# A change to a kernel

A Trainium2 kernel in raw Bass for eight cores. Each change is traced through the code before it is run; then its result is given, and at the end why.

## The reference

~~~python
import math
import jax, jax.numpy as jnp
from jax import lax
import numpy as np
D_MODEL = 1024
BATCH = 8
SEQ = 2048
DEPTH = 1
DEC_BATCH = 128
DEC_SEQ = 8
PAST_LEN = 16384
PAGE_SIZE = 128
D_MIX = D_MODEL
D_REC = D_MIX // 2
D_CONV = D_MIX - D_REC
H_REC = 4
DK = D_REC // H_REC
DV = D_REC // H_REC
CONV_W = 3
D_FF = 4 * D_MODEL
CHUNK = 64
N_MOD = 6
N_IN = 4 * D_REC + 3 * D_CONV
SPLITS = (D_REC, 2 * D_REC, 3 * D_REC, 4 * D_REC,
          4 * D_REC + D_CONV, 4 * D_REC + 2 * D_CONV)
EPS = 1e-6
kernel_name = "hymba_hgrn2_shortconv_adaln_step"
def rms_norm(x):
    xf = x.astype(jnp.float32)
    y = xf * lax.rsqrt(jnp.mean(xf * xf, axis=-1, keepdims=True) + EPS)
    return y.astype(x.dtype)
def hgrn2_chunked(q, k, logf, v, s0):
    b, l, h, dk = q.shape
    dv = v.shape[-1]
    c = math.gcd(l, CHUNK)
    n = l // c
    f32 = jnp.float32
    q = q.astype(f32).reshape(b, n, c, h, dk)
    k = k.astype(f32).reshape(b, n, c, h, dk)
    logf = logf.astype(f32).reshape(b, n, c, h, dk)
    v = v.astype(f32).reshape(b, n, c, h, dv)
    cum = jnp.cumsum(logf, axis=2)
    last = cum[:, :, -1:]
    q_dec = q * jnp.exp(cum)
    k_dec = k * jnp.exp(-cum)
    scores = jnp.einsum("bntHk,bnsHk->bnHts", q_dec, k_dec)
    causal = jnp.tril(jnp.ones((c, c), dtype=bool))
    scores = jnp.where(causal, scores, 0.0)
    o_intra = jnp.einsum("bnHts,bnsHv->bntHv", scores, v)
    k_end = k * jnp.exp(last - cum)
    upd = jnp.einsum("bnsHk,bnsHv->nbHkv", k_end, v)
    decay = jnp.exp(last[:, :, 0]).transpose(1, 0, 2, 3)
    def step(s, inp):
        d, u = inp
        return d[..., None] * s + u, s
    s_fin, s_prev = lax.scan(step, s0.astype(f32), (decay, upd))
    o_inter = jnp.einsum("bntHk,nbHkv->bntHv", q_dec, s_prev)
    o = (o_intra + o_inter).reshape(b, l, h, dv)
    return o, s_fin
def short_conv(u, buf, w):
    l = u.shape[1]
    full = jnp.concatenate([buf.astype(u.dtype), u], axis=1)
    y = w[0] * full[:, 0:l]
    for j in range(1, CONV_W):
        y = y + w[j] * full[:, j:j + l]
    return y, full[:, -(CONV_W - 1):]
def hybrid_layer(x, c, s_rec, s_conv, lb, w_ada, b_ada, w_in, w_conv, g_onorm,
                 w_out, w_up, w_down):
    bsz, l, _ = x.shape
    mod = jax.nn.silu(c) @ w_ada + b_ada
    sh1, sc1, g1, sh2, sc2, g2 = jnp.split(mod[:, None, :], N_MOD, axis=-1)
    h = rms_norm(x) * (1 + sc1) + sh1
    proj = h @ w_in
    q, fz, i, g, gb, gc, hv = jnp.split(proj, SPLITS, axis=-1)
    fz32 = fz.astype(jnp.float32).reshape(bsz, l, H_REC, DK)
    lb_h = lb.reshape(H_REC, DK)
    logf = jnp.log(lb_h + (1.0 - lb_h) * jax.nn.sigmoid(fz32))
    k = (1.0 - lb_h) * jax.nn.sigmoid(-fz32)
    o_rec, s_rec_new = hgrn2_chunked(q.reshape(bsz, l, H_REC, DK), k, logf,
                                     i.reshape(bsz, l, H_REC, DV), s_rec)
    o_rec = o_rec * lax.rsqrt(jnp.mean(o_rec * o_rec, axis=-1, keepdims=True) + EPS)
    o_rec = (o_rec.reshape(bsz, l, D_REC) * g_onorm).astype(x.dtype) * jax.nn.silu(g)
    y_conv, s_conv_new = short_conv(gc * hv, s_conv, w_conv)
    o_conv = gb * y_conv
    mix = jnp.concatenate([o_rec, o_conv], axis=-1) @ w_out
    x = x + g1 * mix
    h2 = rms_norm(x) * (1 + sc2) + sh2
    x = x + g2 * (jnp.square(jax.nn.relu(h2 @ w_up)) @ w_down)
    return x, s_rec_new.astype(s_rec.dtype), s_conv_new.astype(s_conv.dtype)
def setup_inputs(seed: int = 0) -> dict:
    key = jax.random.key(seed)
    ks = jax.random.split(key, 16)
    f32 = jnp.float32
    nrm = lambda k, shp, s: jax.random.normal(k, shp, f32) * s
    return {
        "x_prompt": nrm(ks[0], (BATCH, SEQ, D_MODEL), 1.0),
        "x_sample": nrm(ks[1], (DEC_BATCH, DEC_SEQ, D_MODEL), 1.0),
        "state_rec": nrm(ks[2], (DEPTH, DEC_BATCH, H_REC, DK, DV), 1.0),
        "state_conv": nrm(ks[3], (DEPTH, DEC_BATCH, CONV_W - 1, D_CONV), 1.0),
        "c_prompt": nrm(ks[4], (BATCH, D_MODEL), 1.0),
        "c_sample": nrm(ks[5], (DEC_BATCH, D_MODEL), 1.0),
        "lower_bounds": nrm(ks[6], (DEPTH + 1, D_REC), 0.1),
        "w_ada": nrm(ks[7], (DEPTH, D_MODEL, N_MOD * D_MODEL), 0.5 * D_MODEL ** -0.5),
        "b_ada": nrm(ks[8], (DEPTH, N_MOD * D_MODEL), 0.02),
        "w_in": nrm(ks[9], (DEPTH, D_MODEL, N_IN), D_MODEL ** -0.5),
        "w_conv": nrm(ks[10], (DEPTH, CONV_W, D_CONV), CONV_W ** -0.5),
        "g_onorm": 1.0 + nrm(ks[11], (DEPTH, D_REC), 0.02),
        "w_out": nrm(ks[12], (DEPTH, D_MIX, D_MODEL), D_MIX ** -0.5),
        "w_up": nrm(ks[13], (DEPTH, D_MODEL, D_FF), D_MODEL ** -0.5),
        "w_down": nrm(ks[14], (DEPTH, D_FF, D_MODEL), D_FF ** -0.5),
        "g_final": 1.0 + nrm(ks[15], (D_MODEL,), 0.02),
    }
def reference(x_prompt, x_sample, state_rec, state_conv, c_prompt, c_sample,
              lower_bounds, w_ada, b_ada, w_in, w_conv, g_onorm, w_out, w_up,
              w_down, g_final):
    lbs = jnp.cumsum(jax.nn.softmax(lower_bounds.astype(jnp.float32), axis=0), axis=0)
    xp, xs = x_prompt, x_sample
    rec_p, conv_p, rec_s, conv_s = [], [], [], []
    for layer in range(DEPTH):
        wl = (w_ada[layer], b_ada[layer], w_in[layer], w_conv[layer], g_onorm[layer],
              w_out[layer], w_up[layer], w_down[layer])
        s_rec0 = jnp.zeros((xp.shape[0], H_REC, DK, DV), state_rec.dtype)
        s_conv0 = jnp.zeros((xp.shape[0], CONV_W - 1, D_CONV), state_conv.dtype)
        xp, sr_p, sc_p = hybrid_layer(xp, c_prompt, s_rec0, s_conv0, lbs[layer], *wl)
        xs, sr_s, sc_s = hybrid_layer(xs, c_sample, state_rec[layer], state_conv[layer],
                                      lbs[layer], *wl)
        rec_p.append(sr_p)
        conv_p.append(sc_p)
        rec_s.append(sr_s)
        conv_s.append(sc_s)
    y_prompt = rms_norm(xp) * g_final
    y_sample = rms_norm(xs) * g_final
    new_rec_prompt = jnp.stack(rec_p)
    new_conv_prompt = jnp.stack(conv_p)
    new_rec_sample = jnp.stack(rec_s)
    new_conv_sample = jnp.stack(conv_s)
    return (y_prompt, y_sample, new_rec_prompt, new_conv_prompt, new_rec_sample, new_conv_sample)
~~~

## The kernel

This version passes the check below. Parts that the changes do not touch are left out, as marked.

~~~python
import heapq
import math
from contextlib import ExitStack
import numpy as np
import concourse.bass as bass
import concourse.mybir as mybir
from concourse.ap import AP
from concourse.bass_utils import run_bass_kernel_spmd
F32 = mybir.dt.float32
BF16 = mybir.dt.bfloat16
ALU = mybir.AluOpType
AF = mybir.ActivationFunctionType
EPS = 1e-6
NCORES = 8
CR8, CSL, NCF = 0, 16, 33
CI, CM64, CM8, NCD, CO, CS64, CS8, NCB_ = 0, 128, 256, 384, 384, 512, 1024, 1536
ENGS = ["pe", "act", "dve", "pool", "sp"]
class Buf:
    __slots__ = ("name", "w", "r", "rng", "group", "ov", "dram", "sub", "old")
    def __init__(self, name, rng=None, group=None):
        self.name = name
        self.w = None
        self.r = []
        self.rng = rng
        self.group = group
        self.ov = None
        self.sub = {}
        self.old = []
    def renew(self):
        self.r, self.sub, self.old = [], {}, [o for o in self.all() if o is not None]
    def all(self):
        return self.old + [self.w] + self.r + [o for w, r in self.sub.values() for o in [w] + r]
# ... lines 33 to 35 left out
class Prog:
    DMA_BW = 330.0
    HW_SHARE = 0.15
    SWDGE_DEPTH = 6
    LAT = {"pe": 200.0, "act": 180.0, "dve": 180.0, "pool": 200.0, "sp": 60.0}
    OWN = 190.0
    PE_SLACK = 300.0
    DMA_SLACK = 4000.0
    POOL_SLACK = 3000.0
    BANKS = ["B%d" % i for i in range(8)]
    CAPS = {"G": (2, 4), "M": (1, 2), "N": (0, 1), "U": (2, 3), "O": (1, 2), "D": (0, 1), "P": (0, 2), "X": (0, 8), "Y": (0, 1)}
    FIFO = "PXUN"
    def __init__(self, nc):
        self.nc = nc
        self.ops = []
        self.bufs = {}
        self.chans = {}
        self.base = 0
        self.swdge = []
        self.tenants = []
        self.vb_of = {}
    def bank(self, cls):
        k = len(self.tenants)
        name = "%s~%d" % (cls, k)
        self.bufs[name] = Buf(name)
        self.tenants.append((cls, name))
        self.vb_of[name] = k
        return k, name
    def buf(self, name, rng=None, group=None):
        assert name not in self.bufs, name
        x = self.bufs[name] = Buf(name, rng, group)
        return x
    def b(self, name):
        x = self.bufs.get(name)
        if x is None:
            x = self.bufs[name] = Buf(name)
        return x
    def overlaps(self, x):
        if x.ov is None:
            x.ov = []
            if x.rng is not None:
                for y in self.bufs.values():
                    if y is not x and y.rng is not None and y.rng[0] < x.rng[1] and x.rng[0] < y.rng[1]:
                        if x.group is None or x.group != y.group:
                            x.ov.append(y)
        return x.ov
    def op(self, eng, fn, r=(), w=(), cost=100.0, dma=None, prio=None):
        o = Op()
        o.eng, o.fn, o.cost, o.dma = eng, fn, cost, dma
        o.idx = len(self.ops)
        o.prio = self.base + o.idx if prio is None else prio
        o.signal = False
# ... lines 88 to 91 left out
        def add(d, raw):
            if d is None or d is o:
                return
            preds[d.idx] = preds.get(d.idx, False) or raw
        for x, s in reads:
            if s:
                add(x.sub[s][0] if s in x.sub and x.sub[s][0] is not None else x.w, True)
            else:
                add(x.w, True)
# ... lines 101 to 116 left out
        o.chan = None
        if dma is not None and eng == "pool":
            if len(self.swdge) >= self.SWDGE_DEPTH:
                o.preds.append((self.swdge[-self.SWDGE_DEPTH], True))
            self.swdge.append(o)
        if dma is not None:
            key = eng + ((":in:" + writes[0][0].name) if (writes and (writes[0][0].rng is not None or not reads)) else (":out:" + reads[0][0].name))
            o.chan = key
            self.chans.setdefault(key, 0)
# ... lines 126 to 132 left out
        for x, s in reads:
            if (x, s) not in writes and (x, "") not in writes:
                if s:
                    x.sub.setdefault(s, (None, []))[1].append(o)
# ... lines 137 to 140 left out
    def schedule(self):
        ops = self.ops
        succ = [[] for _ in ops]
        for o in ops:
            o.nleft = len(o.preds)
            o.est = 0.0
            for d, raw in o.preds:
# ... lines 148 to 153 left out
        ev = []
        left = [0] * len(self.tenants)
        members = [[] for _ in self.tenants]
        for o in ops:
            for v in o.vbs:
                left[v] += 1
                members[v].append(o)
        home = [None] * len(self.tenants)
        idle = list(self.BANKS)
        count = {c: 0 for c in self.CAPS}
        turn = {c: [v for v in reversed(range(len(self.tenants))) if self.tenants[v][0] == c] for c in self.CAPS}
        last_in = {}
        follow = []
        def room(o):
            for v in o.vbs:
                if home[v] is None:
                    c = self.tenants[v][0]
                    if c in self.FIFO and v != turn[c][len(turn[c]) - 1]:
                        return False
                    spare = len(idle) - sum(max(0, min(lo - count[k], len(turn[k]))) for k, (lo, hi) in self.CAPS.items() if k != c)
                    if count[c] >= self.CAPS[c][1] or (spare <= 0 if count[c] >= self.CAPS[c][0] else not idle):
                        return False
            return True
        def settle(o):
            for v in o.vbs:
                if home[v] is None:
                    home[v] = idle.pop(0)
                    turn[self.tenants[v][0]].remove(v)
                    count[self.tenants[v][0]] += 1
                    for d in members[last_in[home[v]]] if home[v] in last_in else ():
                        follow.append((o.idx, d.idx))
                    last_in[home[v]] = v
        S = {"seq": 0, "tq": 0.0, "win": 0, "wbusy": 0.0, "cold": True}
        def push(t, kind, o):
            S["seq"] += 1
            heapq.heappush(ev, (t, S["seq"], kind, o))
        def rates():
            hw = [k for k in ("sp", "act") if queue[k]]
            if queue["pool"]:
                r = {k: self.HW_SHARE / len(hw) for k in hw}
                r["pool"] = 1.0 - (self.HW_SHARE if hw else 0.0)
                return r
            return {k: 1.0 / len(hw) for k in hw}
        def next_fluid():
            r = rates()
            return S["tq"] + min(queue[k][0][1] / v for k, v in r.items()) if r else None
        def advance(to):
            while S["tq"] < to - 1e-9:
                r = rates()
                if not r:
                    S["tq"] = to
                    return
                step = min(min(queue[k][0][1] / v for k, v in r.items()), to - S["tq"])
                S["tq"] += step
                for k, v in r.items():
                    queue[k][0][1] -= v * step
                for k in r:
                    if queue[k][0][1] <= 1e-6:
# ... lines 212 to 214 left out
            def roll(to):
                while (S["win"] + 1) * 3413.0 <= to:
                    S["cold"] = S["wbusy"] < 0.5 * 3413.0
                    S["wbusy"] = 0.0
                    S["win"] += 1
# ... lines 220 to 229 left out
        def start(e, now):
            if busy[e]:
                return
            while late[e] and late[e][0][0] <= now + 1e-6:
                o = heapq.heappop(late[e])[2]
                heapq.heappush(ready[e], (o.prio, o.idx, o))
# ... lines 236 to 256 left out
        def finish(o, now):
# ... lines 258 to 261 left out
            for q in succ[o.idx]:
                if q.dma is not None and q.eng == "pool" and o.dma is None:
                    x = now + self.LAT[o.eng] + self.POOL_SLACK
                elif o.dma is not None:
# ... lines 266 to 281 left out
        while True:
            nf = next_fluid()
            if not ev and nf is None:
                break
            if not ev or (nf is not None and nf < ev[0][0]):
                advance(nf + 1e-9)
                continue
# ... lines 289 to 306 left out
            else:
                start(o.eng, t)
        stuck = {self.tenants[v][1]: left[v] for v in range(len(home)) if home[v] is not None and left[v] > 0}
        assert sum(len(v) for v in order.values()) == len(ops), ("banks held", stuck, len(idle))
        self.model_end = end
        return home, {e: [o.idx for o in order[e]] for e in ENGS}, follow
    def ordered(self, plan):
        for i, d in plan[2]:
            self.ops[i].preds.append((self.ops[d], False))
        return {e: [self.ops[i] for i in plan[1][e]] for e in ENGS}
    def emit(self, plan):
# ... lines 318 to 328 left out
        emitted = set()
        total = len(self.ops)
        while len(emitted) < total:
            moved = False
            for e in ENGS:
                while ptr[e] < len(order[e]):
                    o = order[e][ptr[e]]
                    if any(d.idx not in emitted for d, _ in o.preds):
# ... lines 337 to 339 left out
                    for d, raw in sorted(o.preds, key=lambda x: -pos[x[0].idx]):
                        if d.chan is not None:
                            key, val = d.chan, d.chn
                        else:
                            if d.eng == e and o.chan is None and e == "pe":
                                continue
                            key, val = d.eng, pos[d.idx] + 1
# ... lines 347 to 350 left out
                    for key in list(need):
                        val, d = need[key]
                        if any(k2 != key and d2.snap.get(key, 0) >= val for k2, (v2, d2) in need.items()):
                            del need[key]
                    for key, (val, d) in need.items():
# ... lines 356 to 372 left out
        with ExitStack() as es:
            esem = {e: es.enter_context(nc.semaphore("sem_" + e)) for e in ["pe", "act", "dve", "pool"]}
            csem = {}
            for i, c in enumerate(self.chans):
                csem[c] = es.enter_context(nc.semaphore("ch%d" % i))
# ... lines 378 to 400 left out
            def _(t):
                run("pe", t)
            @block.scalar
            def _(t):
                run("act", t)
            @block.vector
            def _(t):
                run("dve", t)
            @block.gpsimd
            def _(t):
                run("pool", t)
            @block.sync
            def _(t):
                run("sp", t)
def nfree(ap):
    n = 1
    for d in ap.shape[1:]:
        n *= d
    return n
def build_program():
    return assemble(assemble(None))
def assemble(plan):
    nc = bass.Bass("TRN2", target_bir_lowering=False)
    def din(name, shape):
        return nc.dram_tensor(name, shape, F32, kind="ExternalInput").ap()
    def dout(name, shape):
        return nc.dram_tensor(name, shape, F32, kind="ExternalOutput").ap()
# ... lines 428 to 435 left out
    x1_d = nc.dram_tensor("x1", [17, 128, 1024], F32, kind="Internal").ap()
    rows_d = nc.dram_tensor("rows", [2, 51, 1024], BF16, kind="Internal").ap()
    kv_d = nc.dram_tensor("kvs", [2, 128, 512], BF16, kind="Internal").ap()
    P = Prog(nc)
    es = ExitStack()
    es.enter_context(nc.allow_non_contiguous_dma(reason="small one-time strided vector loads / state rows"))
    def mm(specs, r, w, prio=None):
        specs = list(specs)
        def fn(e):
            ins = None
            for (o_, l_, r_, st, sp_) in specs:
                ins = e.matmul(o_, lhsT=l_, rhs=r_, start=st, stop=sp_, skip_group_check=True)
            return ins
        c = sum(max(nfree(s[2]) * 0.4167 + 2.5, 25.0) for s in specs)
        return P.op("pe", fn, r, w, c, prio=prio)
    def tr(specs, r, w, prio=None):
        specs = list(specs)
        def fn(e):
            ins = None
            for (o_, i_, id_) in specs:
                ins = e.transpose(out=o_, in_=i_, identity=id_)
            return ins
        return P.op("pe", fn, r, w, 56.0 * len(specs), prio=prio)
    def act(out, in_, func, r, w, scale=None, bias=None, accum=None, prio=None):
        kw = {}
# ... lines 461 to 471 left out
    def vec_cost(eng, ap, mode):
        n = nfree(ap)
        return (75.0 + n * 1.042 / mode) if eng == "dve" else (100.0 + n * 2.3)
    def tt(eng, out, in0, in1, op, r, w, prio=None, mode=1.0):
        return P.op(eng, lambda e: e.tensor_tensor(out=out, in0=in0, in1=in1, op=op), r, w, vec_cost(eng, out, mode), prio=prio)
    def ts(eng, out, in0, s1, s2, op0, op1, r, w, prio=None, mode=2.0):
        if op1 is None:
            f = lambda e: e.tensor_scalar(out=out, in0=in0, scalar1=s1, scalar2=None, op0=op0)
        else:
            f = lambda e: e.tensor_scalar(out=out, in0=in0, scalar1=s1, scalar2=s2, op0=op0, op1=op1)
        return P.op(eng, f, r, w, vec_cost(eng, out, mode), prio=prio)
    def stt(out, in0, scalar, in1, op0, op1, r, w, prio=None):
        return P.op("dve", lambda e: e.scalar_tensor_tensor(out=out, in0=in0, scalar=scalar, in1=in1, op0=op0, op1=op1),
                    r, w, vec_cost("dve", out, 1.0) + 45.0, prio=prio)
    def scan(out, d0, d1, r, w, prio=None):
        return P.op("dve", lambda e: e.tensor_tensor_scan(out=out, data0=d0, data1=d1, initial=0.0, op0=ALU.mult, op1=ALU.add),
                    r, w, vec_cost("dve", out, 0.5), prio=prio)
    def copy(eng, out, in_, r, w, prio=None):
        if eng == "act":
            return act(out, in_, AF.Copy, r, w, prio=prio)
        return P.op(eng, lambda e: e.tensor_copy(out=out, in_=in_), r, w, vec_cost(eng, out, 1.0), prio=prio)
    def memset(eng, ap, val, w):
        return P.op(eng, lambda e: e.memset(ap, val), [], w, 200.0)
    def dma(eng, out, in_, r, w, nbytes, prio=None, after=()):
        c = {"pool": 1000.0, "sp": 600.0, "act": 100.0}[eng]
        o = P.op(eng, lambda e: e.dma_start(out=out, in_=in_), r, w, c, dma=float(nbytes), prio=prio)
        o.preds += [(d, True) for d in after]
        return o
    at = {"p": 0}
    top = {"m": 0}
    def place(name, shape, dt=F32, offset=None):
        n = 1
        for d in shape[1:]:
            n *= d
        size = n * (4 if dt == F32 else 2)
        size = (size + 31) // 32 * 32
        if offset is None:
            offset = at["p"]
            at["p"] += size
        t = nc.alloc_sbuf_tensor_at(name, shape, dt, offset=SB0 + offset)
        return t, (offset, offset + size)
    def one(name, shape, dt=F32, offset=None):
        t, rg = place(name, shape, dt, offset)
        P.buf(name, rg)
        return t
    SB0 = (nc.sbuf_base + 63) // 64 * 64
    SBN = nc.sbuf_usable_end - SB0
    class Ring:
        def __init__(self, name, n, shape, dt=F32, offset=None):
            self.t, self.names, self.i = [], [], 0
            for k in range(n):
                t, rg = place("%s%d" % (name, k), shape, dt, offset)
                if offset is not None:
                    offset = rg[1]
                P.buf("%s%d" % (name, k), rg)
                self.t.append(t)
                self.names.append("%s%d" % (name, k))
            self.end = rg[1]
        def take(self):
            k = self.i % len(self.t)
            self.i += 1
            P.bufs[self.names[k]].renew()
            return self.t[k], self.names[k]
# ... lines 535 to 552 left out
    def mix_slot(i, offset=None):
        t, rg = place("mix%d" % i, [128, 8, 256], BF16, offset)
        for j in range(8):
            P.buf("mix%d_%d" % (i, j), (rg[0] + j * 512, rg[0] + (j + 1) * 512))
        mix.append(t)
# ... lines 558 to 580 left out
    WX = Ring("WX", 4, [128, 512], F32, offset=u0 + 16384)
# ... lines 582 to 598 left out
    WR = Ring("W", 9, [128, 512])
    class View(Ring):
        def __init__(self, items):
            self.t, self.names, self.i = [x[0] for x in items], [x[1] for x in items], 0
    wall = list(zip(WR.t, WR.names)) + list(zip(WX.t, WX.names))
    NBR = View(wall[0:2]); WT = View(wall[2:5]); WF = View(wall[5:9]); ER = View(wall[9:13])
# ... lines 605 to 607 left out
    xnR = Ring("xn", 2, [128, 1024])
    xrR = Ring("xr", 3, [128, 1024])
    xG = at["p"]
    Gp = one("Gp", [128, 1024]); Gs = one("Gs", [128, 1024])
    SR = Ring("S", 2, [128, 512], F32, offset=xG + 4096)
# ... lines 613 to 638 left out
    PSB = {n_: nc.alloc_psum_tensor(n_, [128, 512], F32) for n_ in Prog.BANKS}
    class Banks:
        def __init__(self, cls):
            self.cls = cls
        def take(self):
            k, n = P.bank(self.cls)
            return PSB[plan[0][k] if plan else "B0"], n
    GA, MR, NR, UR, OR, DR, PR, GB, YB = (Banks(c) for c in "GMNUODPXY")
# ... lines 647 to 649 left out
    def load_ada(j):
        t, n = (ada0R if j < 4 else adaR).take()
        ada_slot[j] = (t, n)
        dma("pool", flat(t), wada_d[j], [], [n], MB2)
    def load_in(j):
        dma("pool", flat(win[j]), win_d[j], [], [win_n[j]], MB2)
    def load_states():
        for q in range(2):
            dma("pool", flat(St[q]), srec_d[:, q * 4096:(q + 1) * 4096], [], [St_n[q]], MB2)
    def load_out(j):
        dma("pool", flat(wout[j]), wout_d[j], [], [wout_n[j]], MB2)
    def load_up(j):
        dma("pool", flat(wup[j]), wup_d[j], [], [wup_n[j]], MB2)
    def load_dn(j, after=()):
        dma("pool", flat(wdn[j]), wdn_d[j], [], [wdn_n[j]], MB2, after=after)
# ... lines 665 to 699 left out
    def gate_rows(bi, g, half, dst, dst_n):
# ... lines 701 to 718 left out
        dma("sp", rows_d[g][:, half * 512:(half + 1) * 512], dst, [dst_n], ["rows%d_%d" % (g, half)], 51 * 1024)
    def fetch_rows(g, buf):
        x, xn = buf
        v = x[:].bitcast(BF16)[0:51, 0:1024]
        dma("sp", v, rows_d[g], ["rows%d_0" % g, "rows%d_1" % g], [xn], 51 * 2048)
        return v, xn
    def spread(buf):
        x, xn = buf
        v = x[:].bitcast(BF16)[0:51, 0:128]
        copy("dve", v.rearrange("p (s t) -> p s t", t=8), selb[0:51, 1:17].unsqueeze(2).to_broadcast([51, 16, 8]), ["selb"], [xn])
        return v, xn
    def select(row, row_n, half, banks, sel=None):
        G, gn = (Gs, "Gs") if sel else (Gp, "Gp")
        bank, bn = banks.take()
        lhs, ln_ = sel if sel else (selb[0:51, 0:1].to_broadcast([51, 128]), "selb")
        mm([(bank[:, :], lhs, row, True, True)], [ln_, row_n], [bn])
        copy("act", G[:, half * 512:(half + 1) * 512], bank[:, :], [bn], ["%s#%d" % (gn, half)])
    def rstd(src, src_n, junk, junk_n):
        s_, sn = stR.take()
        act(junk, src, AF.Square, [src_n], [junk_n, sn], accum=s_[:])
        act(s_[:], s_[:], AF.Ln, [sn], [sn], scale=1.0 / 1024, bias=EPS)
        act(s_[:], s_[:], AF.Exp, [sn], [sn], scale=-0.5)
        return s_, sn
    def fetch(src_d, rdeps, ring=None, eng="act"):
        x, xn = (ring or xnR).take()
        dma(eng, x[:], src_d, rdeps, [xn], 128 * 4096)
        return x, xn
    def normed(src_d, rdeps, buf=None):
        x, xn = buf or fetch(src_d, rdeps)
        nb, nbn = NBR.take()
        nbv = nb[:].bitcast(BF16)
        s_, sn = rstd(x[:], xn, nbv, nbn)
        ts("dve", nbv, x[:], s_[:], None, ALU.mult, None, [xn, sn], [nbn])
        return nbv, nbn
# ... lines 753 to 788 left out
    def norm_first(ti):
        hi = (0, 2, 1)[ti]
        hcnt[0] += 1
        nbs = [normed(None, None, x) for x in xs_first[ti]]
        for jh in range(2):
            M, Mn = NR.take()
            Mb = M[:, :].bitcast(BF16)
            for b in range(2):
                tr([(Mb[:, j * 256 + b * 128:j * 256 + (b + 1) * 128], nbs[b][0][:, (jh * 4 + j) * 128:(jh * 4 + j + 1) * 128], ident)
                    for j in range(4)], [nbs[b][1], "cB"], [Mn])
            copy("act" if jh else "dve", nT[ti][:, jh * 4:(jh + 1) * 4, :], Mb[:, :].rearrange("p (j t) -> p j t", t=256), [Mn], ["nT%d#%d" % (ti, jh)])
        return hT[hi], "hT%d" % hi
    def load_first(ti):
        xs_first[ti] = [fetch(xp_d[(ti * 2 + b) * 128:(ti * 2 + b + 1) * 128, :], [], xeR if ti == 1 else None, "pool") for b in range(2)]
    def mod_first(ti, shift):
        h, hn = hs[ti]
        for jj in range(8):
            if shift:
                ts("dve", h[:, jj, :], nT[ti][:, jj, :], modT[:, 8 + jj, 0:1], modT[:, jj, 0:1], ALU.mult, ALU.add,
                   ["nT%d#%d" % (ti, jj // 4), "modT0#%d" % (jj // 4), "modT1#%d" % (jj // 4)], ["%s#%d" % (hn, jj)])
            else:
                ts("dve", h[:, jj, :], nT[ti][:, jj, :], modT[:, 8 + jj, 0:1], None, ALU.mult, None, ["nT%d#%d" % (ti, jj // 4), "modT1#%d" % (jj // 4)], ["%s#%d" % (hn, jj)])
    def shift_first():
        v = modT[:, 0:8, 0:1]
        copy("dve", shl[:, :, 0:1], v, ["modT0"], ["shl"])
        tt("dve", shl[:, :, 1:2], v, shl[:, :, 0:1], ALU.subtract, ["modT0", "shl"], ["shl"])
        bank, bn = DR.take()
        for hd in range(4):
            mm([(bank[:, hd * 2:hd * 2 + 2], win[1][:, k, hd * 128:(hd + 1) * 128], shl[:, k, :], k == 0, k == 7) for k in range(8)],
               [win_n[1], "shl"], [bn])
        copy("dve", cfe[:], bank[:, 0:8], [bn], ["cfe"])
        c3 = cfe[:].rearrange("p (h a) -> p h a", a=2)
        tt("dve", c3[:, :, 0:1], c3[:, :, 0:1], c3[:, :, 1:2], ALU.add, ["cfe"], ["cfe"])
        act(ecf[:], c3[:, :, 0:1].rearrange("p h a -> p (h a)"), AF.Exp, ["cfe"], ["ecf"], scale=-1.0)
    state = {"T": None, "dec": None, "uc": None, "mixi": 0}
    def proj(h, hn, blk, heads, TT):
        bank, bn = GA.take()
        for i, hd in enumerate(heads):
            mm([(bank[:, i * TT:(i + 1) * TT], win[blk][:, k, hd * 128:(hd + 1) * 128], h[:, k, 0:TT], k == 0, k == 7) for k in range(8)],
               [win_n[blk], hn], [bn])
        return bank, bn
    def mixer_tile(kind, ti, last, h, hn, xblk, mark=()):
        TT = 256 if kind == "p" else 128
        NB = TT // 128
        C = 64 if kind == "p" else 8
        NCH = TT // C
        NCB = 128 // C
        NH = 512 // TT
# ... lines 837 to 840 left out
        qd, nk, Eg = {}, {}, {}
        third = kind == "p" and ti == 2
        first = kind == "p" and ti < 2
        As = []
        for g, heads in enumerate(groups):
# ... lines 846 to 889 left out
        def hv(d, hd, a, b):
            g, i = hd // NH, hd % NH
            return d[g][0][:, i * TT + a:i * TT + b]
        def dn(d):
            return [d[g][1] for g in range(len(groups))]
        yield "Q"
        sg = {}
# ... lines 897 to 929 left out
            def inter(ci, sb, sbn):
                mm([(O[:, hd * 128 + ci * C:hd * 128 + (ci + 1) * C], sb[:, hd * 128:(hd + 1) * 128],
                     hv(qd, hd, t0 + ci * C, t0 + (ci + 1) * C), False, ci == NCB - 1) for hd in range(4)], [sbn] + dn(qd), [On])
            def bdec(dt_, c):
                return dt_[:, :, c:c + 1].to_broadcast([128, 4, 128])
# ... lines 935 to 981 left out
        for g, ccs in enumerate(groups):
# ... lines 983 to 1001 left out
            else:
                for i, cc in enumerate(ccs):
                    if i > 0 and i % 2 == 0:
                        ub, ubn = ubR.take()
                    uf = ub[:].rearrange("p a b -> p (a b)")
# ... lines 1007 to 1037 left out
        for b in range(NB):
            xr, xrn = xrR.take()
            src = xp_d[(ti * 2 + b) * 128:(ti * 2 + b + 1) * 128, :] if kind == "p" else xs_d[:, :]
            dma("sp", xr[:], src, [], [xrn], 128 * 4096, after=mark)
# ... lines 1042 to 1049 left out
    def fetch2(blk):
        return fetch(x1_d[blk], ["x1_%d" % blk], None, "sp")
    def norm2(blocks, h2T, pre, s0=0, got=()):
        for i, blk in enumerate(blocks):
            s = s0 + i
            x = got[i] if i < len(got) else fetch2(blk)
            if pre == "h2T0_":
                P.bufs[x[1]].w.slack = 14000.0
            nbv, nbn = normed(None, None, x)
            dst = h2T0[:, s, :, :] if pre == "h2T0_" else h2T[:, :, s * 128:(s + 1) * 128]
            if blk == SAMPLE:
                sample_mod(nbv, nbn, dst, pre + "%d" % s, 0, 16, 24, x)
                continue
            M, Mn = NR.take()
            Mb = M[:, :].bitcast(BF16)
            tr([(Mb[:, j * 128:(j + 1) * 128], nbv[:, j * 128:(j + 1) * 128], ident) for j in range(8)], [nbn, "cB"], [Mn, pre + "%d" % s])
            for j in range(8):
                ts("dve", dst[:, j, :], Mb[:, j * 128:(j + 1) * 128], modT[:, 24 + j, 0:1], modT[:, 16 + j, 0:1],
                   ALU.mult, ALU.add, [Mn, "modT2#%d" % (j // 4), "modT3#%d" % (j // 4)], [pre + "%d#%d" % (s, j)], mode=1.0)
    def up(blocks, h2T, pre, f0=0, f1=32):
        N = 128 * len(blocks)
        for fc in range(f0, f1):
            bank, bn = GB.take()
            if pre == "h2T0_":
                o3, rhs = bank[:, 0:N].rearrange("p (s t) -> p s t", t=128), lambda k: h2T0[:, :, k, :]
            else:
                o3, rhs = bank[:, 0:N], lambda k: h2T[:, k, 0:N]
            mm([(o3, wup[fc // 4][:, k, (fc % 4) * 128:(fc % 4 + 1) * 128], rhs(k), k == 0, k == 7) for k in range(8)],
               [wup_n[fc // 4]] + [pre + "%d" % s for s in range(len(blocks))], [bn])
            if pre == "h2T0_":
                act(bank[:, 0:N], bank[:, 0:N], AF.Relu, [bn], [bn])
                act(uT[:, fc, 0:N], bank[:, 0:N], AF.Square, [bn], ["uT%d" % fc])
                continue
            W, Wn = WB.take()
            act(W[:, 0:N], bank[:, 0:N], AF.Relu, [bn], [Wn])
            tt("dve", uT[:, fc, 0:N], W[:, 0:N], bank[:, 0:N], ALU.mult, [Wn, bn], ["uT%d" % fc])
            if states and fc % 8 == 4:
                state_step(states.pop(0))
    def state_step(ci):
        v3 = lambda t: t[:].rearrange("p (h v) -> p h v", v=128)
        S, Sn = SR.take()
        dma("sp", S[:], srec_d[:, ci * 512:(ci + 1) * 512], [], [Sn], 262144)
        ts("dve", kmS[:], kS[:], cF[:, CR8 + ci:CR8 + ci + 1], None, ALU.mult, None, ["kS", "cF"], ["kmS", "modT0", "modT1"], mode=1.0)
        U, Un = YB.take()
        mm([(U[:, hd * 128:(hd + 1) * 128], kmS[:, hd * 128:(hd + 1) * 128], vS[:, hd * 128:(hd + 1) * 128], True, True)
            for hd in range(4)], ["kmS", "vS"], [Un])
        tt("dve", S[:], S[:], U[:, :], ALU.subtract, [Sn, Un], [Sn])
        tt("pool", v3(S), v3(S), decS.t[0][:, :, ci:ci + 1].to_broadcast([128, 4, 128]), ALU.mult, [Sn, "decs0"], [Sn])
        dma("sp", recs_d[ci], S[:], [Sn], ["recs%d" % ci], 262144)
    def down(blocks, first):
        banks = {}
        xr = {}
        for s, blk in enumerate(blocks):
            xr[s] = xrR.take()
            dma("sp", xr[s][0][:], x1_d[blk], ["x1_%d" % blk], [xr[s][1]], 128 * 4096)
        def part(s, dh, a):
            bank, bn = banks[(s, dh)]
            mm([(bank[:, :], uT[:, a * 8 + k, s * 128:(s + 1) * 128], wdn[dh * 4 + a][:, k, :], a == 0 and k == 0, a == 3 and k == 7)
                for k in range(8)], ["uT%d" % (a * 8 + k) for k in range(8)] + [wdn_n[dh * 4 + a]], [bn])
        def evac(s, dh):
            bank, bn = banks[(s, dh)]
            G, gn = (Gs, "Gs") if blocks[s] == SAMPLE else (Gp, "Gp")
            W, Wn = WB.take()
            sl = slice(dh * 512, (dh + 1) * 512)
            x, xn = xr[s]
            tt("dve", W[:], bank[:, :], G[:, sl], ALU.mult, [bn, gn], [Wn])
            tt("pool", x[:, sl], x[:, sl], W[:], ALU.add, ["%s#%d" % (xn, dh), Wn], ["%s#%d" % (xn, dh)])
        def final(s):
            x, xn = xr[s]
            W, Wn = WB.take()
            s_, sn = rstd(x[:], xn, W[:].bitcast(BF16), Wn)
            stt(x[:], x[:], s_[:], gfin_b[:], ALU.mult, ALU.mult, [xn, sn, "gfin_b"], [xn])
            blk = blocks[s]
            dst = ys_d[:, :] if blk == SAMPLE else yp_d[blk * 128:(blk + 1) * 128, :]
            dma("sp", dst, x[:], [xn], ["y%d" % blk], 128 * 4096)
        def finish(s):
            x, xn = xr[s]
            sums = []
            pieces = [(0, 512, "pool"), (512, 768, "dve"), (768, 1024, "dve")]
            for c0, c1, eng in pieces:
                bank, bn = GB.take()
                dh, h0 = c0 // 512, c0 % 512
                for a in range(4):
                    mm([(bank[:, 0:c1 - c0], uT[:, a * 8 + k, s * 128:(s + 1) * 128], wdn[dh * 4 + a][:, k, h0:h0 + c1 - c0],
                         a == 0 and k == 0, a == 3 and k == 7) for k in range(8)],
                       ["uT%d" % (a * 8 + k) for k in range(8)] + [wdn_n[dh * 4 + a]], [bn])
                W, Wn = WB.take()
                tt("dve", W[:, 0:c1 - c0], bank[:, 0:c1 - c0], Gp[:, c0:c1], ALU.mult, [bn, "Gp"], [Wn])
                tt(eng, x[:, c0:c1], x[:, c0:c1], W[:, 0:c1 - c0], ALU.add, [xn + "#%d" % c0, Wn], [xn + "#%d" % c0])
                s_, sn = stR.take()
                act(W[:].bitcast(BF16)[:, 0:c1 - c0], x[:, c0:c1], AF.Square, [xn + "#%d" % c0], [Wn, sn], accum=s_[:])
                sums.append((s_, sn))
                if c1 < 1024:
                    tt("pool", x[:, c0:c1], x[:, c0:c1], gfin_b[:, c0:c1], ALU.mult, [xn + "#%d" % c0, "gfin_b"], [xn + "#%d" % c0])
            (a_, an), (b_, bn), (s_, sn) = sums
            tt("dve", a_[:], a_[:], b_[:], ALU.add, [an, bn], [an])
            ts("dve", a_[:], a_[:], 1.0 / 1024, EPS, ALU.mult, ALU.add, [an], [an])
            act(s_[:], s_[:], AF.Ln, [sn, an], [sn], scale=1.0 / 1024, bias=a_[:])
            act(s_[:], s_[:], AF.Exp, [sn], [sn], scale=-0.5)
            blk = blocks[s]
            rows = yp_d[blk * 128:(blk + 1) * 128, :]
            y, yn = xnR.take()
            stt(y[:, 768:1024], x[:, 768:1024], s_[:], gfin_b[:, 768:1024], ALU.mult, ALU.mult, [xn + "#768", sn, "gfin_b"], [yn + "#1"])
            ts("dve", y[:, 512:768], x[:, 512:768], s_[:], None, ALU.mult, None, [xn + "#512", sn], [yn + "#0"])
            z, zn = xnR.take()
            act(z[:, 0:512], x[:, 0:512], AF.Copy, [xn + "#0", sn], [zn], scale=s_[:])
            dma("act", rows[:, 0:512], z[:, 0:512], [zn], ["y%da" % blk], 128 * 2048)
            dma("sp", rows[:, 512:1024], y[:, 512:1024], [yn], ["y%db" % blk], 128 * 2048)
        if first:
            for dh in range(2):
                for s in range(len(blocks)):
                    banks[(s, dh)] = GB.take()
                for a in range(4):
                    for s in range(len(blocks)):
                        part(s, dh, a)
                for s in range(len(blocks)):
                    evac(s, dh)
            for s in range(len(blocks)):
                final(s)
        else:
            for s in range(len(blocks)):
                if blocks[s] == 15:
                    finish(s)
                    continue
                for dh in range(2):
                    banks[(s, dh)] = GB.take()
                    for a in range(4):
                        part(s, dh, a)
                    evac(s, dh)
                final(s)
    def keep():
        dma("sp", kS[:], kv_d[0], ["kvd0"], ["kS"], 131072)
        dma("sp", vS[:], kv_d[1], ["kvd1"], ["vS"], 131072)
        states.extend(range(16))
    SAMPLE = 16
    states = []
    tiles = [("p", 0), ("p", 1), ("p", 2), ("p", 3), ("s", 0), ("p", 4), ("p", 5), ("p", 6), ("p", 7)]
    hs = {}
    bgroups = [[0, 1, SAMPLE], [2, 3, 4], [5, 6, 7], [8, 9, 10], [11, 12, 13], [14, 15]]
    late = []
    def gen(n_):
        kind, ti = tiles[n_]
        return mixer_tile(kind, ti, kind == "p" and ti == 7, hs[n_][0], hs[n_][1], SAMPLE if kind == "s" else ti * 2, late if n_ < 3 else ())
    load_first(0)
    load_ada(2); load_ada(3)
    load_in(1)
    load_first(1)
    load_ada(0); load_ada(1)
    load_in(2)
    for n_ in range(2):
        hs[n_] = norm_first(n_)
    mod_block(2, True, 8, 8)
    mod_block(3, False, 8, 8)
    gs = [gen(0), gen(1)]
    def steps(ns, names):
        for step in names:
            for n_ in ns:
                assert next(gs[n_]) == step
    for n_ in range(2):
        mod_first(n_, False)
    steps((0, 1), "A")
    mod_block(0, True, 0, 0)
    mod_block(1, False, 0, 0)
    shift_first()
    for n_ in range(2):
        mod_first(n_, True)
    steps((0, 1), "FV")
    hs[2] = norm1(*tiles[2], eng="pool")
    for j in (0, 3, 5, 6, 4):
        load_in(j)
    gs.append(gen(2))
    steps((0, 1), "Q")
    steps((2,), "FVQ")
    steps((0, 1, 2), "G")
    late.append([o for o in P.ops if o.eng == "pe"][-1])
    copy("dve", selb[:], cF[:, CSL:CSL + 17], ["cF"], ["selb"])
    load_ada(4); load_ada(5)
    load_out(0)
    steps((0, 1, 2), "R")
    for half in range(2):
        gate_rows(4 + half, 0, half, grow[0:51, :], "grow")
        select(grow[0:51, :], "grow", half, DR)
    steps((0, 1), "CHB")
    load_out(1)
    hs[3] = norm1(*tiles[3])
    steps((2,), "CHB")
    rw = fetch_rows(0, xrR.take())
    sel = spread(WT.take())
    for half in range(2):
        select(rw[0][:, half * 512:(half + 1) * 512], rw[1], half, DR, sel)
    dma("sp", ucar[:].rearrange("p c t -> p (c t)"), scv_d[:, :], [], ["ucar"], 128 * 512, after=late)
    load_ada(6); load_ada(7)
    def late_mod(q):
        for i in range(2):
            mod_block(6 + 2 * q + i, i == 0, 24 + 8 * q, 16 + 8 * q)
    late_mod(0)
    load_ada(8); load_ada(9)
    for g_ in gs:
        for _ in g_:
            pass
    def walk():
        for n_ in range(3, 7):
            hs[n_ + 1] = norm1(*tiles[n_ + 1])
            for step in gen(n_):
                yield n_, step
            yield n_, None
        hs[8] = norm1(*tiles[8])
        g7, g8 = gen(7), gen(8)
        for n_, g, k in ((7, g7, 4), (8, g8, 4), (7, g7, 9), (8, g8, 9)):
            for _ in range(k):
                step = next(g, None)
                yield n_, step
                if step is None:
                    break
    for n_, step in walk():
            if n_ == 5 and step is None:
                load_up(0); load_up(1)
            if n_ == 3 and step == "F":
                late_mod(1)
                load_ada(10); load_ada(11)
            if n_ == 3 and step == "G":
                for half in range(2):
                    gate_rows(10 + half, 1, half, grow1[0:51, half * 512:(half + 1) * 512], "grow1#%d" % half)
                load_states()
            if step == "B" and n_ in (5, 6, 7):
                norm2(bgroups[0][n_ - 5:n_ - 4], None, "h2T0_", n_ - 5)
            if step == "R" and n_ + 1 == len(tiles):
                got = [fetch2(blk) for blk in bgroups[1][:2]]
            if step == "B" and n_ + 1 == len(tiles):
                for j in range(2, 8):
                    load_up(j)
                load_dn(0)
                load_dn(1)
    mixed = [[o for o in P.ops if o.eng == "pe"][-1]]
    for j in range(2, 8):
        load_dn(j, mixed)
    WB = WT = View(wall[2:6])
    rw = fetch_rows(1, WB.take())
    for n_, bl in enumerate(bgroups):
        if n_ == 0:
            up(bl, None, "h2T0_", 0, 12)
            norm2(bgroups[1], h2T, "h2T", 0, got)
            up(bl, None, "h2T0_", 12, 32)
            sel = spread(WB.take())
            for half in range(4):
                select(rw[0][:, half % 2 * 512:(half % 2 + 1) * 512], rw[1], half % 2, GB, sel if half > 1 else None)
            dma("sp", gfin_b[:], gfin_d.partition_broadcast(128), [], ["gfin_b"], 128 * 4096)
        else:
            if n_ == 1:
                keep()
            up(bl, h2T, "h2T")
        if 0 < n_ < len(bgroups) - 1:
            norm2(bgroups[n_ + 1], h2T, "h2T")
        down(bl, n_ == 0)
    if plan is None:
        es.close()
        return P.schedule()
    P.emit(plan)
    es.close()
    return nc
def _consts():
    cf = np.zeros((128, NCF), np.float32)
    p = np.arange(128)
    s_, t_ = p[:, None], p[None, :]
    cf[np.arange(51), CSL + np.arange(51) % 17] = 1
    for c in range(16):
        cf[:, CR8 + c] = (p // 8 == c)
    cb = np.zeros((128, NCD), np.float32)
    cb[:, CI:CI + 128] = np.eye(128, dtype=np.float32)
    cb[:, CM64:CM64 + 128] = -((s_ // 64 == t_ // 64) & (t_ >= s_)).astype(np.float32)
    cb[:, CM8:CM8 + 128] = -((s_ // 8 == t_ // 8) & (t_ >= s_)).astype(np.float32)
    return cf, cb
_CACHE = {}
def kernel(x_prompt, x_sample, state_rec, state_conv, c_prompt, c_sample, lower_bounds, w_ada, b_ada,
           w_in, w_conv, g_onorm, w_out, w_up, w_down, g_final):
    f = lambda a: np.ascontiguousarray(np.asarray(a, dtype=np.float32))
    x_prompt, x_sample, state_rec, state_conv = f(x_prompt), f(x_sample), f(state_rec), f(state_conv)
    c_prompt, c_sample = f(c_prompt), f(c_sample)
    if "nc" not in _CACHE:
        _CACHE["nc"] = build_program()
    nc = _CACHE["nc"]
    cf, cb = _consts()
    blk = lambda w: np.ascontiguousarray(f(w).reshape(8, 128, -1, 512).transpose(2, 1, 0, 3).reshape(-1, 128, 4096))
    wdn = f(w_down)[0].reshape(4, 8, 128, 2, 512).transpose(3, 0, 2, 1, 4).reshape(8, 128, 4096)
    ba = f(b_ada)[0]
    vecs = np.concatenate([ba.reshape(48, 128), f(lower_bounds).reshape(8, 128), f(w_conv)[0].reshape(12, 128), f(g_onorm)[0].reshape(4, 128)])
    shared = dict(w_ada=blk(w_ada[0]), w_in=blk(w_in[0]), w_out=blk(w_out[0]), w_up=blk(w_up[0]), w_down=np.ascontiguousarray(wdn),
                  vecs=np.ascontiguousarray(vecs.T),
                  g_final=f(g_final), constF=cf, constB=cb)
    in_maps = []
    for c in range(NCORES):
        m = dict(shared)
        m["xp"] = x_prompt[c]
        m["xs"] = np.ascontiguousarray(x_sample[16 * c:16 * (c + 1)].reshape(128, 1024))
        m["srec"] = np.ascontiguousarray(state_rec[0, 16 * c:16 * (c + 1)].transpose(2, 0, 1, 3).reshape(128, 8192))
        m["sconvT"] = np.ascontiguousarray(state_conv[0, 16 * c:16 * (c + 1)].reshape(32, 4, 128).transpose(2, 1, 0).reshape(128, 128))
        cc = np.concatenate([c_prompt[c:c + 1], c_sample[16 * c:16 * (c + 1)]], axis=0)
        m["ccT"] = np.ascontiguousarray(cc.reshape(17, 8, 128).transpose(2, 1, 0).reshape(128, 136))
        in_maps.append(m)
    res = run_bass_kernel_spmd(nc, in_maps, core_ids=list(range(NCORES)))
    R = res.results
    y_prompt = np.stack([R[c]["yp"] for c in range(NCORES)], axis=0)
    y_sample = np.concatenate([R[c]["ys"].reshape(16, 8, 1024) for c in range(NCORES)], axis=0)
    rec_p = np.stack([R[c]["recp"].reshape(128, 4, 128).transpose(1, 0, 2) for c in range(NCORES)], axis=0)[None]
    conv_p = np.stack([R[c]["convp"].reshape(128, 4, 2).transpose(2, 1, 0).reshape(2, 512) for c in range(NCORES)], axis=0)[None]
    rec_s = np.concatenate([R[c]["recs"].reshape(16, 128, 4, 128).transpose(0, 2, 1, 3) for c in range(NCORES)], axis=0)[None]
    conv_s = np.concatenate([R[c]["convs"].reshape(128, 4, 16, 2).transpose(2, 3, 1, 0).reshape(16, 2, 512) for c in range(NCORES)], axis=0)[None]
    return (y_prompt.astype(np.float32), y_sample.astype(np.float32), rec_p.astype(np.float32),
            conv_p.astype(np.float32), rec_s.astype(np.float32), conv_s.astype(np.float32))
~~~

## The check

Each version is built for the chip and then run in the instruction-level simulator with its race detector on. The run must end, and the outputs must be finite and agree with the reference within bounds. A version can fail by a data race, a semaphore race, a deadlock, NaN or inf, wrong values, a read of memory that it has not written, or a refusal by the build. The simulator fills memory that was never written with NaN and refuses most reads of bytes that still belong to an earlier tile. The race detector takes semaphore waits and drains, with what follows from them, as order. Queue order serves between TensorE's matmuls and transposes, except in the row-tile case below; on another engine it does not order a compute instruction's write after an earlier compute instruction's read, whatever the distance. It also counts as data races, when nothing orders them, two engines on one PSUM bank and 32-partition quadrant, reads included; two matmuls from different row tiles of one tiling mode into one bank and quadrant; and two Pool instructions in which different Q7 cores both read or both write the same 16 partitions, the cores being counted from each operand's start partition. A wait on an engine's compute instruction covers its earlier compute instructions. Most reads of SBUF or PSUM bytes last written under another tensor's name are refused, padding included.

## Change 1, to the kernel above

~~~diff
--- before.py
+++ after.py
@@ -1274,6 +1274,7 @@
             if step == "B" and n_ in (5, 6, 7):
                 norm2(bgroups[0][n_ - 5:n_ - 4], None, "h2T0_", n_ - 5)
             if step == "R" and n_ + 1 == len(tiles):
+                rw = fetch_rows(1, xrR.take())
                 got = [fetch2(blk) for blk in bgroups[1][:2]]
             if step == "B" and n_ + 1 == len(tiles):
                 for j in range(2, 8):
@@ -1284,7 +1285,6 @@
     for j in range(2, 8):
         load_dn(j, mixed)
     WB = WT = View(wall[2:6])
-    rw = fetch_rows(1, WB.take())
     for n_, bl in enumerate(bgroups):
         if n_ == 0:
             up(bl, None, "h2T0_", 0, 12)
~~~

### Trace

1. Hunk by hunk.
- Hunk 1 adds `rw = fetch_rows(1, xrR.take())` in the walk, at `step == "R" and n_ + 1 == len(tiles)`. It touches one of three `xrR` slots ([128,1024] F32), `rows_d[1]`, the names `rows1_0`/`rows1_1` and a channel `sp:in:xr?`.
- Hunk 2 removes `rw = fetch_rows(1, WB.take())`. The first `WB` slot, wall[2], is no longer consumed by it, and its DMA goes.

2. When does the new line run? `tiles` has 9 entries, so n_ must be 8. The order is g7 ×4 (F V Q G), g8 ×4 (F V Q G), g7 up to 9, g8 up to 9. On the third leg g7 gives R C H B, then None and the break. On the fourth, g8 gives R, where the fetch fires once. The name `rw` then holds the new value until the selects of `n_ == 0`; nothing between rebinds it.

3. Is `rows_d[1]` written by then? `gate_rows(10 + half, 1, half, ...)` is called at n_ == 3, step G. Its last printed line writes `rows1_0` and `rows1_1`. The fetch lists both names as reads, so `add(x.w, True)` gives it both stores as predecessors. The Trainium skill's DMA page asks for a semaphore wait when one DMA reads what another wrote; these raw dependencies ask for exactly that. The unprinted part of `gate_rows` is unchanged.

4. Shape. `x[:].bitcast(BF16)[0:51, 0:1024]` needs 2048 bytes per partition. An `xr` row is 4096 bytes, so it fits, using the first half. The old W tile had exactly 2048. The same form already serves as `fetch_rows(0, xrR.take())`. The DMA moves bf16 to bf16, so SP has no cast to do. The selects read [0:51] and columns 0:512 or 512:1024, all written by this DMA.

5. Is the slot recycled before the selects? Call it m. After R, tile 8 is kind "p" with NB = 2, so `for b in range(NB)` takes m+1 and m+2. Three slots exist, so m is untouched. Then `up(bl, None, "h2T0_", 0, 12)` takes none, `norm2` with `got` uses `xnR` through `fetch2`, and `up(..., 12, 32)` continues before any WB take. The four selects are recorded. Only then does `down(bgroups[0], True)` take m, m+1, m+2 for blocks 0, 1, 16. One further take would have broken this; no printed line has one.

6. Write into m: is it ordered after the old tenant? Tile 7's two takes sit in m-2 and m-1, so m last held a tile 6 buffer. `renew()` puts the old writer, readers and sub entries in `old`, and `all()` supplies them. The DMA therefore has the old accesses to wait for. Later, `down`'s DMA into m finds the four PE selects in `old`, so it cannot overwrite early. Every select puts `row_n` in its reads.

7. Channel semaphore. The key is `sp:in:` plus the buffer name, because the write has a `rng`. It is shared with ordinary loads of that slot. Can two be in flight? The next load into m waits on selects that waited on this one, and this one waits on the tile 6 loads' consumers. The counts stay serial. The waits in `emit` are partly left out and unchanged.

8. WB rotation. `WB = WT = View(wall[2:6])` starts at 0. Formerly fetch took wall[2] and spread wall[3]; now `spread(WB.take())` gets wall[2]. During n_ == 0 no WB take precedes it, since the h2T0 path of `up` ends in `continue`. Each take calls `renew()` on the shared Buf, so W2's mixer-era accesses order the DVE copy. The copy writes [0:51, 0:128] of the bf16 view, which is what select reads. Later WB takes shift by one with the same tracking.

9. Could the earlier hold cause a cycle? Slot m is awaited only by `down`, recorded after the selects. Tile 8's loads into m+1 and m+2 wait on tile 7 only. All predecessors point backwards in program order. Bank tenants keep their creation order; selects still use `GB`, now with an input that can arrive sooner. X banks in `down` are released by the DVE multiply into W, not by the `xr` load. The greedy timing model may reorder, but no printed constraint closes a loop.

10. Aliases. `xrR` is placed at running offsets and `xG` is taken after it, so Gp, Gs and `SR` lie beyond. Some placement lines are not printed, so an alias there stays unseen. No space is added.

11. Forecast: the riskiest access is the PE read of slot m after tile 8's takes. It closes through three slots, exactly two takes, and the selects recorded before `down`. The greedy bank schedule carries the remaining small risk; a pass is expected.

Verdict before the run: it passes the check (chance of passing: 92 in 100).

### Result

The version passed the check. It also gave the right result on a Trainium2 chip.

## Why change 1 passed

A near version produced NaN or inf:

~~~text
NonfiniteError: xr2_155 has 49 nan elements, 0.1876531862745098%
~~~

From that version to this one:

~~~diff
--- before.py
+++ after.py
@@ -1274,7 +1274,6 @@
             if step == "B" and n_ in (5, 6, 7):
                 norm2(bgroups[0][n_ - 5:n_ - 4], None, "h2T0_", n_ - 5)
-            if step == "F" and n_ + 1 == len(tiles):
+            if step == "R" and n_ + 1 == len(tiles):
                 rw = fetch_rows(1, xrR.take())
-            if step == "R" and n_ + 1 == len(tiles):
                 got = [fetch2(blk) for blk in bgroups[1][:2]]
             if step == "B" and n_ + 1 == len(tiles):
~~~

The added fetch could most easily have broken through reuse of its `xrR` slot before the four selects read it. Counting takes from zero: `fetch_rows(0, ...)` and tiles n_ = 0 to 7 make 16, because the sample tile takes one and the seven prompt tiles two each. The new fetch is take 16, slot `xr1`. Tile 8 then takes 17 and 18, `xr2` and `xr0`. The selects are recorded before `down` takes slot `xr1` again. The line `if step == "R" and n_ + 1 == len(tiles):` keeps it right, since tile 7 has finished by then.

In the near version, `if step == "F" and n_ + 1 == len(tiles):` fires before tile 7's takes. The fetch is take 14, slot `xr2`; tile 7 takes 15 and 16, and tile 8 takes 17, `xr2` again. `renew()` and the later load order that overwrite, so no race arises. The selects then read tile 8's F32 data through a BF16 view. The message fits: it names `xr2`, and 49 elements at 0.18765% is 49 of 26,112, which is 51 × 512, one select's row operand. The reading instruction is likely a select; the message names only the buffer. The rule, that this ring holds its last three takes, comes from the code.

The trace in hindsight. The forecast was right. Step 5 decided it: three slots, two takes by tile 8, then the selects. Step 9 is false twice. "All predecessors point backwards in program order": `follow.append((o.idx, d.idx))` adds edges to an earlier bank tenant's members, whose index may be higher. "Bank tenants keep their creation order": that is forced only for the classes in `FIFO = "PXUN"`, not for G, M, O, D or Y. The pass settles the doubt about a cycle for this schedule, and step 10's unseen aliases as far as the check sees them. Steps 3 and 7 leaned partly on left-out lines of `gate_rows` and `emit`.

To carry over. When a ring-buffer fetch is moved earlier among interleaved generators, count every take of that ring between the fetch and its last reader, in the order the generators actually run; dependency tracking orders an overwrite but does not preserve the value.
